# A change to a kernel

A Trainium2 kernel in raw Bass. Each change is traced through the code before it is run; then its result is given, and at the end why.

## The inputs

From the reference program:

~~~python
D_MODEL = 1024
BATCH = 1
SEQ = 512
DEPTH = 1
DEC_BATCH = 8
DEC_SEQ = 1
PAST_LEN = 1024
PAGE_SIZE = 128
POOL_WIDTH = 256
POOL_WINDOWS = (2, 4, 8, 16)
POOL_GROUPS = len(POOL_WINDOWS)
POOL_GROUP_DIM = POOL_WIDTH // POOL_GROUPS
POOL_BUF = max(POOL_WINDOWS) - 1
ATTN_HEADS = 6
HEAD_DIM = 64
ATTN_WIDTH = ATTN_HEADS * HEAD_DIM
DILATED = ((128, 1), (512, 4), (2048, 16))
ATTN_REACH = max(w for w, _ in DILATED)
ATTN_BLOCK = 128
CONV_WIDTH = D_MODEL - POOL_WIDTH - ATTN_WIDTH
CONV_KERNEL = 31
CONV_BUF = CONV_KERNEL - 1
MIX_WIDTH = POOL_WIDTH + ATTN_WIDTH + CONV_WIDTH
IN_PROJ_WIDTH = POOL_WIDTH + 3 * ATTN_WIDTH + 2 * CONV_WIDTH
N_EXPERTS = 32
TOP_K = 4
D_EXPERT = D_MODEL
SWIGLU_ALPHA = 1.702
SWIGLU_LIMIT = 7.0
MOE_BLOCK = 128
DEEPNORM_ALPHA = (2 * DEPTH) ** 0.25
DEEPNORM_BETA = (8 * DEPTH) ** -0.25
LN_EPS = 1e-5
kernel_name = "hymba_pool_dilated_conformer_moe_step"
~~~

The reference program's inputs, by name, type and shape:

~~~text
x_prompt: float32 [1, 512, 1024]
x_sample: float32 [8, 1, 1024]
state_pool: float32 [1, 8, 15, 256]
state_conv: float32 [1, 8, 30, 384]
cache_attn_k: float32 [1, 8, 1024, 6, 64]
cache_attn_v: float32 [1, 8, 1024, 6, 64]
w_in: float32 [1, 1024, 2176]
pool_w: float32 [1, 4, 64, 64]
pool_scale: float32 [1, 256]
conv_w: float32 [1, 31, 384]
conv_b: float32 [1, 384]
conv_ln_g: float32 [1, 384]
conv_ln_b: float32 [1, 384]
w_o: float32 [1, 1024, 1024]
ln1_g: float32 [1, 1024]
ln1_b: float32 [1, 1024]
router_w: float32 [1, 1024, 32]
router_b: float32 [1, 32]
expert_w_in: float32 [1, 32, 1024, 2048]
expert_b_in: float32 [1, 32, 2048]
expert_w_out: float32 [1, 32, 1024, 1024]
expert_b_out: float32 [1, 32, 1024]
ln2_g: float32 [1, 1024]
ln2_b: float32 [1, 1024]
~~~

## The kernel

This version passes the check below. Parts that the changes do not touch are left out, as marked.

~~~python
import math
from contextlib import ExitStack
import numpy as np
import concourse.bass as bass
from concourse import mybir
F32 = mybir.dt.float32
BF16 = mybir.dt.bfloat16
F16 = mybir.dt.float16
I32 = mybir.dt.int32
U32 = mybir.dt.uint32
ALU = mybir.AluOpType
ACT = mybir.ActivationFunctionType
AX = mybir.AxisListType
P = 128
D = 1024
KT = D // P
SEQ = 512
NS = 8
R = SEQ + NS
HALF = R // 2
NT = SEQ // P
POOLW, ATTW, CONVW = 256, 384, 384
# ... lines 23 to 30 left out
NE, TOPK = 32, 4
FF = 1024
FT = FF // P
ALPHA_N = 2.0 ** 0.25
EPS = 1e-5
SW_ALPHA, SW_LIMIT = 1.702, 7.0
MASKED = -1e30
FEW = P // 2
GS = 32
NQ = 4
QC = D // NQ
JG = 5
JR = JG * GS
MAXR = -(-R // GS)
# ... lines 45 to 53 stand in the diff
def _columns(widths):
    at, out = 0, {}
    for name, w in widths:
        out[name] = (at, at + w)
        at += w
    return out, at
CONST, NCONST = _columns([
    ("ident", P), ("tri", P), ("ones", P), ("mean", P), ("invw", 2), ("cnt", 2 * PBUF), ("wmask", 2 * PBUF),
    ("spread", NH * NS), ("headof", NH), ("sbias", 2 * P + 1), ("gather", NS),
    ("diag", NH * NS), ("quarter", 1), ("part", NT + 1), ("tile0", NT + 1), ("exp", NE),
    ("over", MAXN), ("job", 1), ("step", MAXR - 1), ("id32", GS), ("tie", NE), ("tie1", 1), ("place", NE)])
# ... lines 65 to 76 left out
def constants():
# ... lines 78 to 84 left out
    put("tri", (p[:, None] < p[None, :]))
# ... lines 86 to 97 left out
    put("gather", b[:, None] == np.arange(NS))
    hb = np.arange(NH * NS)
    put("diag", (h[:, None] == hb // NS) & (b[:, None] == hb % NS))
    put("quarter", p[:, None] // GS)
    put("part", np.tile(NQ * p[:, None], (1, NT + 1)))
    put("tile0", np.tile(NQ * P * np.arange(NT + 1), (P, 1)))
    put("exp", np.tile(np.arange(NE), (P, 1)))
    put("over", np.tile(JR * np.arange(MAXN), (P, 1)))
    put("job", p[:, None])
    put("step", np.tile(GS * np.arange(1, MAXR), (P, 1)))
# ... lines 108 to 111 left out
    put("id32", (p[:, None] % GS == np.arange(GS)) & (p[:, None] < 3 * NE))
    return c
def empty_lists():
    return np.tile(np.array([NQ * PAD0, 0.0], np.float32), (GS, NE * MAXQ, 1))
# ... lines 116 to 125 left out
class Chain:
    def __init__(self, eng, sem, base=0):
        self.eng, self.sem, self.base, self.n = eng, sem, base, 0
    def mark(self, ins):
        self.n += 1
        ins.then_inc(self.sem, 1)
        return self.n
    def wait(self, n=None):
        self.eng.wait_ge(self.sem, self.base + (self.n if n is None else n))
    def do(self, ins):
        self.mark(ins)
        self.wait()
def layer(nc, xT, x_prompt, x_sample, pool_prefix, conv_prefix, state_pool, state_conv, cache_k, cache_v,
# ... lines 139 to 141 left out
    x1_dram = nc.dram_tensor("x1_rows", [R, D], F32).ap()
    acc_dram = nc.dram_tensor("acc_rows", [R, D], F32).ap()
    lists_dram = nc.dram_tensor("list_rows", [GS, NE * MAXQ, 2], F32).ap()
    with ExitStack() as outer:
        def keep(name, shape, dt=F32):
            return outer.enter_context(nc.sbuf_tensor(name, shape, dt))
        def sem(name):
            return outer.enter_context(nc.semaphore(name))
        ring = keep("ring", [P, UNITS, 2048])
# ... lines 151 to 157 stand in the diff
            return cst[0:rows, lo:hi]
        unit_in = [sem(f"unit_in{u}") for u in range(UNITS)]
        lists_in = sem("lists_in")
        def load_unit(eng, e, j):
            src = e_in[bass.ds(e, 1), j] if j < KT else e_out[bass.ds(e, 1), j - KT]
            eng.dma_start(ring[:, j], src.rearrange("o p n -> p (o n)")).then_inc(unit_in[j], 16)
        first_block(nc, locals())
        moe_block(nc, locals())
def first_block(nc, o):
    xT, x_prompt, x_sample, w_in, w_o, cache_k, cache_v, state_pool, state_conv = (
        o[k] for k in "xT x_prompt x_sample w_in w_o cache_k cache_v state_pool state_conv".split())
    ring, lists, lists_in, jobs, count, brow, C, load_unit = (
        o[k] for k in "ring lists lists_in jobs count brow C load_unit".split())
    x1_dram, acc_dram, lists_dram = o["x1_dram"], o["acc_dram"], o["lists_dram"]
    flat = ring[:, :, :].rearrange("p c n -> p (c n)")
    win = flat[:, 0:KT * PROJ]
    ATTN_IN = POOLW + 3 * ATTW
    wtile = win.rearrange("p (t k n) -> p t k n", k=KT, n=P)
    def tiles_of(lo, hi):
        first = (lo - ATTN_IN) // P if lo >= ATTN_IN else (2 * CONVW + lo) // P
        return slice(first, first + (hi - lo) // P)
# ... lines 179 to 183 left out
    assert pt0 <= KT * 2 * CONVW
    pt = flat[:, pt0:pt0 + 2 * NT * SEQ].rearrange("p (u j q) -> p u j q", u=2, j=NT)
    wo0 = pt0 + 2 * NT * SEQ
    wo = flat[:, wo0:wo0 + KT * D].rearrange("p (k n) -> p k n", k=KT)
    kc0 = 6 * 4096 - NS * 2 * ATTW
    assert wo0 + KT * D <= kc0 and KT * PROJ <= kc0
    kc = flat[:, kc0:].rearrange("p (b t f) -> p b t f", b=NS, t=2)
    vc = kc
    with ExitStack() as ctx:
        def sb(name, shape, dt=F32):
            return ctx.enter_context(nc.sbuf_tensor(name, shape, dt))
        def bsem(name):
            return ctx.enter_context(nc.semaphore(name))
        xt = sb("xt", [P, KT, R])
        late = xt[:, :, :].rearrange("p k r -> p (k r)")
        l1g, l1b = late[:, 0:D], late[:, D:2 * D]
        x1t = late[:, 2 * D:4 * D].rearrange("p (u k r) -> p u k r", u=2, k=KT)
        mix = sb("mix", [P, KT, R])
# ... lines 202 to 213 left out
        x1 = conv[:, 0:2 * D].rearrange("p (u n) -> p u n", u=2)
        bout = conv[0:NE, 2 * D:3 * D]
        accs = [conv[:, 3 * D:4 * D], qT[:, :, :].rearrange("p i r -> p (i r)")[:, 0:D]]
        xtok = sb("xtok", [P, 2, D])
        ktok = xtok[:, 0, 0:2 * ATTW].rearrange("p (u f) -> p u f", u=2)
        ksam, qsam = xtok[0:NS, 1, 0:ATTW], xtok[0:NS, 1, ATTW:2 * ATTW]
        chan = sb("chan_sb", [P, NCHAN])
        pw = sb("pw", [P, 2, P])
        ppre = sb("ppre", [P, 2, NS, PBUF])
        cpre = sb("cpre", [P, 3, NS, CBUF])
        rw = sb("rw", [P, KT, NE])
        rb = sb("rb", [1, NE])
        st = sb("st", [NS + CBUF, POOLW + CONVW])
        ssc = up[:, 1, 2 * P:2 * P + 2 * NH * NS].rearrange("p (t c) -> p t c", t=2)
# ... lines 228 to 234 stand in the diff
        beats = late[0:NE, 2 * D + 28 * NE:2 * D + 29 * NE]
        own = late[0:NE, 2 * D + 29 * NE:2 * D + 29 * NE + 4]
        jw = late[0:1, 2 * D + 30 * NE:2 * D + 30 * NE + NWORD]
        btok = xtok[:, :, :].rearrange("p u n -> p (u n)")
        col48 = sb("col48", [NH * NS, 8])
        ps48 = sb("ps48", [P, 2, NH * NS])
        dg48 = sb("dg48", [NH * NS, NH * NS])
        dnew = sb("dnew", [NS, NH, NS])
        sn = sb("sn", [NS, NH])
# ... lines 244 to 263 left out
        spots = sb("spots", [P, NT + 1, TOPK], I32)
# ... lines 265 to 273 left out
        bT = [ctx.enter_context(nc.psum_tensor(f"bT{i}", [P, 512], F32)) for i in range(2)]
# ... lines 275 to 322 left out
        g_ready = bsem("gates_ready")
# ... lines 324 to 335 left out
        fields_ready = bsem("fields_ready")
        fields_turned = bsem("fields_turned")
        dve = bsem("dve_chain")
# ... lines 339 to 352 left out
        def _(sp):
# ... lines 354 to 407 left out
            sp.dma_start(bout, o["e_bout"][0]).then_inc(ld["bout"], 16)
            stepped(sp, "pv2")
            sp.wait_ge(exp_done, nsteps)
            sp.wait_ge(normed, nsteps)
            for j in range(4):
                load_unit(sp, 0, j)
            stepped(sp, f"wo{NT}")
            for j in range(4, UNITS):
                load_unit(sp, 0, j)
# ... lines 417 to 424 stand in the diff
            nc.gpsimd.memset(u[:, :, 0:CBUF], 0.0).then_inc(zeroed, 1)
            nc.gpsimd.memset(up[:, :, 0:PBUF], 0.0).then_inc(zeroed, 1)
            nc.gpsimd.memset(memb[:, :, :], 0.0).then_inc(zeroed, 1)
            nc.gpsimd.memset(gates[:, :, :], 0.0).then_inc(zeroed, 1)
            nc.gpsimd.memset(chosen4[:, :, :], 0.0).then_inc(zeroed, 1)
            for part in range(3):
                gp.dma_start(btok[part * NE:(part + 1) * NE], o["e_brow"]).then_inc(ld["brow"], 16)
            gp.wait_ge(zeroed, 5)
            sp_ch = Chain(gp, split)
            sp_ch.do(nc.gpsimd.memset(brow[:, :, :, :], 0.0))
            gp.wait_ge(ld["brow"], 48)
            by_quarter = lambda lo, hi: btok[lo:hi].rearrange("p (a c n) -> p c a n", a=2, c=NQ)
            def keep_high(lo, hi):
                for c in range(NQ):
                    sp_ch.mark(nc.gpsimd.tensor_copy(brow[lo:hi, c], by_quarter(lo, hi)[:, c]))
                sp_ch.wait()
            def take_off(lo, hi):
                for c in range(NQ):
# ... lines 443 to 451 left out
            gp.sem_inc(brow_ready, 1)
            def load_rows(i):
                src = x_prompt[0, i * P:(i + 1) * P] if i < NT else x_sample[:, 0]
                gp.dma_start(xtok[0:rows(i), i % 2], src).then_inc(ld[f"xr{i % 2}"], 16)
            def list_rows(i):
                gp.wait_ge(placed_in_lists, i + 1)
                if i == 0:
                    gp.wait_ge(copied, 48)
                for k in range(TOPK):
                    nc.gpsimd.indirect_dma_start(
                        out=lists_dram.rearrange("s q c -> (s q) c"),
                        out_offset=bass.IndirectOffsetOnAxis(ap=spots[0:rows(i), i, k:k + 1], axis=0),
                        in_=pairs[0:rows(i), i, k], in_offset=None,
                        bounds_check=GS * NE * MAXQ - 1, oob_is_err=False).then_inc(listed, 16)
            for n in range(nsteps):
                gp.wait_ge(s_recip, n + 1)
                w = (n % NT + 1) * P
                if n == NS + 2:
                    gp.wait_ge(k_stored[0], 48)
                    gp.wait_ge(k_stored[1], 32)
                    gp.wait_ge(sn_done, 1)
# ... lines 473 to 476 left out
            gp.wait_ge(conv_out, 1)
            gp.wait_ge(ld["l1"], 32)
            for i in range(NT):
                m = rows(i)
                gp.wait_ge(x_scaled, i + 1)
# ... lines 482 to 489 left out
        def _(a):
# ... lines 491 to 494 left out
            a.dma_start(lists_dram, o["lists0"]).then_inc(copied, 16)
# ... lines 496 to 502 left out
            def evac(name, dst, src, scale=1.0, func=ACT.Copy):
# ... lines 504 to 516 left out
            nc.scalar.activation(st[0:PBUF + NS, 0:POOLW], bank("states")[0:PBUF + NS, 0, 0:POOLW], ACT.Copy
# ... lines 518 to 540 left out
            for n in range(nsteps + 4):
# ... lines 542 to 553 left out
                if n >= 4:
# ... lines 555 to 562 left out
                    nc.scalar.activation(pt[:, h % 2, 0:i + 1, i * P:(i + 1) * P],
                                         bT[m % 2][:, 0:(i + 1) * P].rearrange("p (j q) -> p j q", q=P),
                                         ACT.Copy).then_inc(pt_done, 1)
# ... lines 566 to 571 left out
            nc.scalar.activation(ps48[:, :, :], bank("probs")[:, 0, 0:2 * NH * NS].rearrange("p (t c) -> p t c", t=2),
                                 ACT.Copy).then_inc(act, 1)
# ... lines 574 to 583 left out
            def gates_turned(i):
                a.wait_ge(gT_done, i + 1)
                nc.scalar.activation(gT[:, 0:rows(i)], bS[1][0:NE, 0:rows(i)], ACT.Copy).then_inc(gT_ready, 1)
            for i in range(NT + 1):
# ... lines 588 to 590 left out
                for q in range(2):
                    a.wait_ge(x1T_done, 2 * i + q + 1)
                    nc.scalar.activation(x1t[:, i % 2, 4 * q:4 * q + 4, 0:m],
                                         bT[q][:, 0:4 * m].rearrange("p (k r) -> p k r", k=4), ACT.Copy
                                         ).then_inc(x1T_ready, 1)
                if i == 2:
                    a.wait_ge(sy_done, 3)
                    sy = bS[1][:, SY0:SY0 + 3 * 2 * NS].rearrange("p (g b j) -> p g b j", g=3, j=2)
                    nc.scalar.activation(mix[0:HD, 2:5, SEQ:R], sy[0:HD, :, :, 0], ACT.Copy).then_inc(act, 1)
                    nc.scalar.activation(mix[HD:P, 2:5, SEQ:R], sy[HD:P, :, :, 1], ACT.Copy).then_inc(sy_read, 1)
# ... lines 601 to 617 left out
        def _(pe):
# ... lines 619 to 622 left out
            def project(name, lo, waits):
# ... lines 624 to 626 left out
                for h in range(2):
                    if name == "gate0":
                        pe.wait_ge(ld["xt2" if h else "xt"], 16)
                    for k in range(KT):
                        mm = nc.tensor.matmul(b[:, h, 0:HALF], wtile[:, tiles_of(lo, lo + P).start, k],
                                              xt[:, k, h * HALF:(h + 1) * HALF], start=k == 0, stop=k == KT - 1)
# ... lines 633 to 681 left out
            def project_v(i):
                b = begin(f"v{i}")
                for k in range(KT):
                    mm = nc.tensor.matmul(b[0:rows(i), 0, 0:ATTW], xt[:, k, i * P:i * P + rows(i)],
                                          wtile[:, tiles_of(POOLW + 2 * ATTW, POOLW + 3 * ATTW), k],
                                          start=k == 0, stop=k == KT - 1)
# ... lines 688 to 693 left out
            def spread_query(s):
                b = begin(f"qb{s}")
                nc.tensor.matmul(b[:, 0, 0:ATTW], C("ident", NS)[:, s:s + 1].broadcast_to([NS, P]), qsam, start=True, stop=True
# ... lines 697 to 712 left out
            def sample_probs():
# ... lines 714 to 718 left out
                nc.tensor.matmul(b[0:NS, 1, 0:NH * NS], C("gather", NH * NS), dg48[:, :], start=True, stop=True
# ... lines 720 to 743 left out
            def turn(n):
# ... lines 745 to 748 left out
                for j in range(i + 1):
                    mm = nc.tensor.transpose(bT[n % 2][:, j * P:(j + 1) * P], pr[:, n % 3, j * P:(j + 1) * P],
# ... lines 751 to 772 left out
            def out_proj(i):
                b = begin(f"wo{i}")
                if i < NT:
                    for h in range(2):
                        for k in range(KT):
                            mm = nc.tensor.matmul(b[:, h], mix[:, k, i * P:(i + 1) * P],
                                                  wo[:, k, h * 512:(h + 1) * 512], start=k == 0, stop=k == KT - 1)
                else:
                    for k in range(KT):
                        for h in range(2):
                            mm = nc.tensor.matmul(b[h * FEW:h * FEW + NS, h], mix[:, k, SEQ:R],
                                                  wo[:, k, h * 512:(h + 1) * 512], start=k == 0, stop=k == KT - 1)
                mm.then_inc(pe_step, 1)
            def router(i):
                m = rows(i)
                pe.wait_ge(x1_ready, i + 1)
                for q in range(2):
                    if i >= 1:
                        pe.wait_ge(x1T_ready, 2 * i - 1 + q)
                    for k in range(4):
                        mm = nc.tensor.transpose(bT[q][:, k * m:(k + 1) * m], x1[0:m, i % 2, (4 * q + k) * P:(4 * q + k + 1) * P],
# ... lines 794 to 801 left out
                for k in range(KT):
                    if k % 4 == 0:
                        pe.wait_ge(x1T_ready, 2 * i + k // 4 + 1)
                    mm = nc.tensor.matmul(bS[0][0:m, 0:NE], x1t[:, i % 2, k, 0:m], rw[:, k], start=False,
                                          stop=k == KT - 1)
# ... lines 807 to 815 left out
            def expert_bias(i):
                m = rows(i)
                pe.wait_ge(g_ready, i + 1)
# ... lines 819 to 850 left out
                mm = nc.tensor.matmul(bS[0][0:NE, (NT + 3) * NE:(NT + 3) * NE + 1], memb[0:rows(j), j],
                                      trib[0:rows(j), 1, 0:1], start=j == 0, stop=j == NT)
            mm.then_inc(counted, 1)
            pe.wait_ge(placed_ready, 1)
            nc.tensor.matmul(bS[0][:, (NT + 4) * NE:(NT + 6) * NE], C("ones", NE),
                             placed.rearrange("p k e -> p (k e)"), start=True, stop=True).then_inc(ordered, 1)
            for i in (NT - 1, NT):
                expert_bias(i)
            pe.wait_ge(fields_ready, 1)
# ... lines 860 to 865 stand in the diff
            V = nc.vector
            ch = Chain(d, dve)
            d.wait_ge(zeroed, 5)
            def glu(i):
                stepped(d, f"a{i}")
                emptied(d, f"gate{i}")
                V.tensor_tensor(halves(u[:, i, CBUF:]), bank(f"a{i}")[:, :, 0:HALF], halves(sig[:, i]), ALU.mult
                                ).then_inc(freed(f"a{i}"), 1)
            def conv_taps(i, lo, hi):
# ... lines 875 to 898 left out
            for i in range(3):
                ch.mark(V.tensor_tensor(pre[:, i], cpre[:, i], taps[:, i, 0:CBUF].unsqueeze(1).broadcast_to([P, NS, CBUF]),
# ... lines 901 to 907 left out
            for i in range(3):
                ins = V.tensor_scalar(cy[:, i, SEQ:R], conv8[:, i], chn("cb")[:, i:i + 1], None, ALU.add)
                (ch.mark(ins) if i < 2 else ins.then_inc(conv_done, 1))
            emptied(d, "pool1")
            ch.do(V.tensor_tensor(scr[:, :, 0:SEQ], up[:, :, PBUF:PBUF + SEQ], up[:, :, PBUF - 1:PBUF - 1 + SEQ], ALU.add))
            def double(lo, i, src, dst, w):
                p = slice(lo, P)
# ... lines 915 to 931 left out
            for i in range(2):
                ch.mark(V.tensor_tensor(pre[:, i], ppre[:, i], wm[:, i].unsqueeze(1).broadcast_to([P, NS, PBUF]), ALU.mult))
# ... lines 934 to 936 left out
            for i in range(2):
                ins = V.scalar_tensor_tensor(scr2[:, i, SEQ:R], pool8[:, i], C("invw")[:, i:i + 1],
                                             up[:, i, PBUF + SEQ:], ALU.mult, ALU.subtract)
                (ch.mark(ins) if i == 0 else ins.then_inc(pool_d, 1))
            stepped(d, "mean")
            d.wait_ge(conv_done, 1)
            for i in range(3):
                ins = V.tensor_tensor(halves(cy[:, i]), halves(cy[:, i]), bank("mean")[:, :, 0:HALF], ALU.subtract)
                (ch.mark(ins) if i < 2 else ins.then_inc(freed("mean"), 1))
# ... lines 946 to 948 left out
            def sample_scores(s):
# ... lines 950 to 952 left out
                ins = V.tensor_tensor(prod, kc[:, s], bank(f"qb{s}")[:, 0, 0:ATTW].unsqueeze(1).broadcast_to([P, 2, ATTW]),
                                      ALU.mult)
                ins.then_inc(freed(f"qb{s}"), 1)
# ... lines 956 to 970 left out
            for i in range(3):
                ins = V.tensor_tensor(mix[:, 5 + i], cy[:, i], sig[:, i], ALU.mult)
                (ch.mark(ins) if i < 2 else ins.then_inc(conv_out, 1))
# ... lines 974 to 1000 left out
            for n in range(nsteps + 1):
                if n < NS:
                    ins = sample_scores(n)
                    ins.then_inc(scored, 1) if n == NS - 1 else ch.mark(ins)
# ... lines 1005 to 1060 left out
            def route(i):
# ... lines 1062 to 1069 left out
                ch.do(V.tensor_tensor(oh4[0:m], C("exp", m).unsqueeze(1).broadcast_to([m, TOPK, NE]),
                                      chosen4[0:m, i].unsqueeze(2).broadcast_to([m, TOPK, NE]), ALU.is_equal))
# ... lines 1072 to 1077 left out
                ch.do(V.tensor_tensor(og4[0:m], oh4[0:m], pairs[0:m, i, :, 1].unsqueeze(2).broadcast_to([m, TOPK, NE]),
                                      ALU.mult))
                V.tensor_reduce(gates[0:m, i], og4[0:m].rearrange("p k e -> p e k"), AX.X, ALU.add
                                ).then_inc(g_ready, 1)
            def place_in_lists(lo, hi):
                n, first = hi - lo, (lo + 1) % 2
                two = slice(first, first + n)
# ... lines 1085 to 1088 left out
                for i in range(lo, hi):
                    V.tensor_tensor(ranked[:, i - lo], oh2[:, first + i - lo],
                                    ranks[:, i - lo].unsqueeze(1).broadcast_to([P, TOPK, NE]), ALU.mult
# ... lines 1092 to 1095 left out
                ch.do(V.tensor_tensor(past[:, 0:n * TOPK],
                                      C("step").unsqueeze(1).broadcast_to([P, n * TOPK, MAXR - 1]),
                                      flat4(rank4[:, 0:n]).unsqueeze(2).broadcast_to([P, n * TOPK, MAXR - 1]), ALU.is_le))
                ch.mark(V.scalar_tensor_tensor(flat4(spot[:, 0:n]), flat4(rank4[:, 0:n]), float(GS),
                                               flat4(chosen4[:, lo:hi]), ALU.mult, ALU.add))
                ch.do(V.tensor_reduce(flat4(wraps[:, 0:n]), past[:, 0:n * TOPK], AX.X, ALU.add))
                ch.do(V.tensor_scalar(flat4(wraps[:, 0:n]), flat4(wraps[:, 0:n]), 1.0 - GS * NE * MAXQ, None, ALU.mult))
                V.scalar_tensor_tensor(flat4(spots[:, lo:hi]), flat4(spot[:, 0:n]), float(MAXQ), flat4(wraps[:, 0:n]),
# ... lines 1104 to 1115 left out
            ch.mark(V.tensor_tensor(pairs[:, :, :, 0], C("part").unsqueeze(2).broadcast_to([P, NT + 1, TOPK]),
                                    C("tile0").unsqueeze(2).broadcast_to([P, NT + 1, TOPK]), ALU.add))
            V.tensor_copy(trib[:, 0], C("tri")).then_inc(bf_ready, 1)
            V.tensor_copy(trib[:, 1], C("ones")).then_inc(bf_ready, 1)
            def job_table():
# ... lines 1121 to 1124 left out
                ch.mark(V.scalar_tensor_tensor(key, bS[0][0:NE, (NT + 2) * NE:(NT + 3) * NE], float(NE), C("tie", NE),
                                               ALU.mult, ALU.add))
                ch.mark(V.tensor_copy(own[:, 2:3], column))
                ch.do(V.scalar_tensor_tensor(mine, column, float(NE), C("tie1", NE), ALU.mult, ALU.add))
# ... lines 1129 to 1136 left out
                ch.do(V.tensor_tensor(above, row(COUNT).unsqueeze(2).broadcast_to([P, NE, MAXN]),
                                      C("over").unsqueeze(1).broadcast_to([P, NE, MAXN]), ALU.is_gt))
                ch.do(V.tensor_reduce(row(SUM), above, AX.X, ALU.add))
                ch.do(V.tensor_scalar(row(SUM), row(SUM), 1.0, None, ALU.max))
                a, b, w = SUM, SUM2, 1
                while w < NE:
                    ch.mark(V.tensor_copy(tab[:, b, 0:w], tab[:, a, 0:w]))
                    ch.do(V.tensor_tensor(tab[:, b, w:], tab[:, a, w:], tab[:, a, 0:NE - w], ALU.add))
                    a, b, w = b, a, 2 * w
                ch.mark(V.tensor_copy(count[:, :], tab[0:1, a, NE - 1:NE]))
                ch.do(V.tensor_scalar(row(PASSED), row(a), C("job"), None, ALU.is_le))
# ... lines 1148 to 1153 stand in the diff
                ch.mark(V.tensor_tensor(row(EXPERT), row(HERE), row(EXPERT), ALU.mult))
                ch.mark(V.tensor_scalar(fields[:, 2:3], fields[:, 5:6], float(MAXN - 1), None, ALU.min))
                ch.do(V.tensor_tensor(row(HERE), row(HERE), row(COUNT), ALU.mult))
                ch.mark(V.tensor_reduce(fields[:, 1:2], row(EXPERT), AX.X, ALU.add))
                ch.do(V.tensor_reduce(fields[:, 6:7], row(HERE), AX.X, ALU.add))
                ch.do(V.scalar_tensor_tensor(fields[:, 5:6], fields[:, 2:3], -float(JR), fields[:, 6:7],
# ... lines 1160 to 1173 stand in the diff
                by3 = size[:, 0:3 * (NWORD + 1)].rearrange("p (w i) -> p w i", i=3)
                word = jw[:, 0:NWORD]
                ch.do(V.scalar_tensor_tensor(word, by3[:, 1:, 0], 8.0, by3[:, 0:NWORD, 2], ALU.mult, ALU.add))
# ... lines 1177 to 1183 stand in the diff
            for i in range(NT + 1):
                route(i)
                if i < NT - 1:
                    place_in_lists(i, i + 1)
                    acc_start(i)
                    ln1(i + 2)
            place_in_lists(NT - 1, NT + 1)
            d.wait_ge(counted, 1)
            job_table()
# ... lines 1193 to 1195 left out
            ch.wait()
def moe_block(nc, o):
    ring, lists, lists_in, brow, jobs, count, C, sem, load_unit, unit_in = (
        o[k] for k in "ring lists lists_in brow jobs count C sem load_unit unit_in".split())
    x1_dram, acc_dram = o["x1_dram"], o["acc_dram"]
    x1_quarters = x1_dram.rearrange("r (c n) -> (r c) n", n=QC)
    acc_quarters = acc_dram.rearrange("r (c n) -> (r c) n", n=QC)
    with ExitStack() as ctx:
        def sb(name, shape, dt=F32):
# ... lines 1205 to 1214 stand in the diff
        chosen = sb("chosen", [P, GS], BF16)
        idx4 = sb("idx4", [P, AHEAD, JG], I32)
        gate4 = sb("gate4", [P, AHEAD, JG])
        l2g = sb("l2g", [P, D])
        l2b = sb("l2b", [P, D])
        fin = sb("fin", [P, NT + 1, D])
        zeros = sb("zeros", [P, 1], BF16)
        bn2 = sb("bn2", [P, 2, 2, 6])
        mv2 = sb("mv2", [P, NT + 1, 5])
        pu = ctx.enter_context(nc.psum_tensor("pu", [P, JG, 2, QC], F32))
        rest = ctx.enter_context(nc.psum_tensor("rest", [P, 3, 512], F32))
        flat = rest[:, :, :].rearrange("p b n -> p (b n)")
        py = flat[:, 0:JG * QC].rearrange("p (j n) -> p j n", n=QC)
        up_done = bsem("up_done")
        down_done = bsem("down_done")
        pu_read = bsem("pu_read")
        g_ready = bsem("gate_in_sbuf")
        sig_done = bsem("sigmoid_done")
        h_ready = bsem("hidden_ready")
        hid_ready = bsem("hidden_turned")
        chosen_ready = bsem("chosen_ready")
        named = bsem("named")
        gathered = bsem("gathered")
        turned = bsem("rows_turned")
        y_done = bsem("y_done")
        y_free = bsem("y_free")
        scattered = bsem("scattered")
        gathers = bsem("gathers_begun")
        xq_zero = bsem("xq_zero")
# ... lines 1244 to 1258 left out
        def job_count(eng):
            return eng.value_load(count[0:1, 0:1], min_val=NE, max_val=MAXJ)
        block = ctx.enter_context(nc.Block())
        @block.sync
        def _(sp):
            def expert_of(b):
                return sp.value_load(jobs[0:1, 3, bass.ds(b, 1)], min_val=0, max_val=NE - 1)
            first = expert_of(1)
            for k in range(KT):
                sp.wait_ge(up_done, k + 1)
# ... lines 1269 to 1271 left out
            last = job_count(sp)
            with sp.Fori(1, MAXJ) as u:
                with sp.If(u + 1 < last):
                    e = expert_of(u + 1)
                    for k in range(KT):
                        sp.wait_ge(up_done, KT * u + k + 1)
                        load_unit(sp, e, k)
                with sp.Else():
                    sp.nop()
# ... lines 1281 to 1287 stand in the diff
            sp.wait_ge(sums_done, 1)
            for i in (0, 2, 4):
                load_sums(sp, i)
            for i in range(NT + 1):
                sp.wait_ge(y_ready, i + 1)
                dst = o["y_prompt"][0, i * P:(i + 1) * P] if i < NT else o["y_sample"][:, 0]
                sp.dma_start(dst, fin[0:rows(i), i]).then_inc(y_out, 16)
# ... lines 1295 to 1340 stand in the diff
                gp.wait_ge(scaled2, i + 1)
                nc.gpsimd.tensor_tensor(fin[0:m, i], fin[0:m, i], l2b[0:m], ALU.add).then_inc(y_ready, 1)
        @block.tensor
        def _(pe):
            def quarter(c):
                return slice(c * GS, (c + 1) * GS)
            def each_group(groups, f, j=0):
                if j + 1 < JG:
                    with pe.If(groups > j + 1):
                        each_group(groups, f, j + 1)
                return f(j)
            def up(groups, step):
                def bias(j):
                    for c in range(NQ):
                        nc.tensor.matmul(pu[quarter(c), j], chosen[:, :], brow[:, c],
                                         start=True, stop=False, skip_group_check=True)
                def unit(k, j):
                    w = ring[:, k].rearrange("p (a n) -> p a n", a=2)
                    for c in range(NQ):
                        mm = nc.tensor.matmul(pu[quarter(c), j], xgT[:, j, k], w[:, :, c * QC:(c + 1) * QC],
                                              start=False, stop=k == KT - 1, skip_group_check=True)
                    return mm
                each_group(groups, bias)
                for k in range(KT):
                    pe.wait_ge(unit_in[k], 16 * step)
                    each_group(groups, lambda j: unit(k, j)).then_inc(up_done, 1)
            def down(groups, step):
                def unit(q, j):
                    w = ring[:, KT + q].rearrange("p (f n) -> p f n", f=2)
                    for f in range(2):
                        for c in range(NQ):
                            mm = nc.tensor.matmul(py[quarter(c), j], hid[:, j, 2 * q + f],
                                                  w[:, f, c * QC:(c + 1) * QC],
                                                  start=False, stop=q == FT // 2 - 1 and f == 1, skip_group_check=True)
# ... lines 1375 to 1378 left out
                for q in range(FT // 2):
                    pe.wait_ge(unit_in[KT + q], 16 * step - 16)
                    each_group(groups, lambda j: unit(q, j)).then_inc(down_done, 1)
            last = job_count(pe)
            with pe.Fori(0, NWORD) as w:
                word = pe.value_load(jobs[0:1, 0, bass.ds(w, 1)], min_val=0, max_val=8 ** 4 - 1)
                with pe.Fori(0, 3) as i:
                    step = 3 * w + i + 1
                    sizes = word >> (3 * i)
                    with pe.If(step <= last):
                        pe.wait_ge(turned, step)
                        pe.wait_ge(chosen_ready, step)
                        pe.wait_ge(pu_read, step)
                        up((sizes >> 3) & 7, step)
                    with pe.Else():
                        pe.nop()
                    with pe.If(step > 1):
                        with pe.If(step <= last + 1):
                            pe.wait_ge(hid_ready, step)
                            pe.wait_ge(y_done, step)
                            down(sizes & 7, step)
                        with pe.Else():
                            pe.nop()
                    with pe.Else():
                        pe.nop()
        @block.scalar
        def _(a):
            def sigmoid(u):
                a.wait_ge(g_ready, u + 1)
# ... lines 1408 to 1417 stand in the diff
            sigmoid(0)
            last = job_count(a)
            with a.Fori(1, MAXJ) as u:
                with a.If(u < last):
                    sigmoid(u)
                    results(u - 1)
                with a.Else():
                    a.nop()
            results(last - 1)
# ... lines 1427 to 1439 left out
                                         scale=mv2[0:m, i - 1, 2:3]).then_inc(normed2, 1)
        @block.vector
        def _(d):
            V = nc.vector
            ch = Chain(d, dve)
            def choose(e):
                V.tensor_copy(chosen[:, :], C("id32")[:, bass.ds(e, 1)].broadcast_to([P, GS])).then_inc(chosen_ready, 1)
            def name_rows(at, u, block):
                at_job = bass.ds(block * JG, JG)
# ... lines 1449 to 1497 stand in the diff
                m = rows(i)
                d.wait_ge(acc_in[i], 16)
                for h in range(2):
                    fc.mark(V.bn_stats(bn2[0:m, i % 2, h], fin[0:m, i, h * 512:(h + 1) * 512]))
                fc.wait()
                fc.do(V.bn_aggr(mv2[0:m, i, 0:2], bn2[0:m, i % 2].rearrange("p h s -> p (h s)")))
                V.tensor_scalar(mv2[0:m, i, 1:2], mv2[0:m, i, 1:2], EPS, None, ALU.add).then_inc(var2, 1)
            def shift(i):
# ... lines 1506 to 1521 left out
_OUTS = [(1, SEQ, D), (NS, 1, D), (1, 1, PBUF, POOLW), (1, 1, CBUF, CONVW), (1, 1, SEQ, NH, HD), (1, 1, SEQ, NH, HD),
         (1, NS, PBUF, POOLW), (1, NS, CBUF, CONVW), (1, NS, 1, NH, HD), (1, NS, 1, NH, HD)]
def lay_out(inputs):
# ... lines 1525 to 1534 left out
    return {
        "xT": tiles(x.T, KT),
# ... lines 1537 to 1541 left out
        "w_in": tiles(g["w_in"][0], KT).reshape(P, KT, PROJ // P, P).swapaxes(1, 2), "pool_w": blocks, "chan": np.concatenate(per_channel, 1), "w_o": g["w_o"],
        "ln1_g": g["ln1_g"][0], "ln1_b": g["ln1_b"][0],
        "router_w": tiles(g["router_w"][0], KT), "router_b": g["router_b"],
        "e_in": np.ascontiguousarray(np.swapaxes(g["expert_w_in"][0].reshape(NE, NQ, KT, GS, 2 * FF), 1, 2)
                                     ).reshape(NE, KT, P, 2 * FF), "e_brow": g["expert_b_in"][0],
        "e_out": np.ascontiguousarray(np.transpose(g["expert_w_out"][0].reshape(NE, NQ, FT // 2, 2, GS, D),
                                                   (0, 2, 1, 4, 3, 5))).reshape(NE, FT // 2, P, 2 * D),
# ... lines 1549 to 1566 left out
~~~

## The check

Each version is built for the chip and then run in the instruction-level simulator with its race detector on. The run must end, and the outputs must be finite and agree with the reference within bounds. A version can fail by a data race, a semaphore race, a deadlock, NaN or inf, wrong values, a read of memory that it has not written, or a refusal by the build. The simulator fills memory that was never written with NaN and refuses most reads of bytes that still belong to an earlier tile. The race detector takes semaphore waits and drains, with what follows from them, as order. Queue order serves between TensorE's matmuls and transposes, except in the row-tile case below; on another engine it does not order a compute instruction's write after an earlier compute instruction's read, whatever the distance. It also counts as data races, when nothing orders them, two engines on one PSUM bank and 32-partition quadrant, reads included; two matmuls from different row tiles of one tiling mode into one bank and quadrant; and two Pool instructions in which different Q7 cores both read or both write the same 16 partitions, the cores being counted from each operand's start partition. A wait on an engine's compute instruction covers its earlier compute instructions. Most reads of SBUF or PSUM bytes last written under another tensor's name are refused, padding included.

## Change 1, to the kernel above

~~~diff
--- before.py
+++ after.py
@@ -45,9 +45,9 @@
 MAXN = -(-R // JR)
 MAXQ = JG * MAXN
 MAXJ = NE + (TOPK * R - NE) // JR
-NJT = MAXJ + 4
+NJT = MAXJ + 8
 NWORD = -(-(MAXJ + 1) // 3)
-AHEAD = 4
+AHEAD = 6
 UNITS = 12
 PAD0 = R + 4
 ORDER = (0, 30, 10, 9, 15, 11, 22, 1, 25, 21, 24, 7, 18, 5, 17, 14, 23, 2, 28, 19, 4, 16, 12, 26, 8, 20, 3, 27, 6, 29, 13, 31)
@@ -151,7 +151,7 @@
         cst = keep("cst", [P, NCONST])
         lists = keep("lists", [P, NE * MAXQ, 2])
         brow = keep("brow", [P, NQ, 2, QC], BF16)
-        jobs = keep("jobs", [1, 4, NJT], I32)
+        jobs = keep("jobs", [1, 6, NJT], I32)
         count = keep("job_count", [1, 1], I32)
         def C(name, rows=P):
             lo, hi = CONST[name]
@@ -228,7 +228,7 @@
         s48 = sb("s48", [NH * NS, 2 * P + 1])
         tab = late[:, 2 * D:2 * D + 12 * NE].rearrange("p (k e) -> p k e", e=NE)
         above = late[:, 3 * D:3 * D + NE * MAXN].rearrange("p (e t) -> p e t", t=MAXN)
-        fields = late[:, 2 * D + 12 * NE:2 * D + 12 * NE + 8]
+        fields = late[:, 2 * D + 12 * NE:2 * D + 12 * NE + 9]
         more = late[:, 2 * D + 13 * NE:2 * D + 13 * NE + JG - 1]
         jf = late[0:1, 2 * D + 14 * NE:2 * D + 14 * NE + 3 * P].rearrange("p (k b) -> p k b", k=3)
         placed = late[0:NE, 2 * D + 26 * NE:2 * D + 28 * NE].rearrange("p (k e) -> p k e", e=NE)
@@ -417,8 +417,7 @@
             sp.wait_ge(stored, 16 * (NT + 1 + 4))
             sp.wait_ge(copied, 48)
             sp.wait_ge(listed, 16 * TOPK * (NT + 1))
-            for c in range(NQ):
-                sp.dma_start(lists[c * GS:(c + 1) * GS], lists_dram).then_inc(lists_in, 16)
+            sp.dma_start(lists[:, :, :], lists_dram.unsqueeze(0).broadcast_to([NQ, GS, NE * MAXQ, 2])).then_inc(lists_in, 16)
         @block.gpsimd
         def _(gp):
             ch = Chain(gp, pool)
@@ -860,6 +859,7 @@
             for k in range(3):
                 mm = nc.tensor.matmul(bT[0][0:1, k * P:(k + 1) * P], fields[:, k:k + 1], C("ident"),
                                       start=True, stop=True)
+            mm = nc.tensor.matmul(bT[0][0:1, 3 * P:4 * P], fields[:, 0:1], C("tri"), start=True, stop=True)
             mm.then_inc(fields_turned, 1)
         @block.vector
         def _(d):
@@ -1148,6 +1148,7 @@
                 ch.mark(V.tensor_reduce(fields[:, 3:4], row(PASSED), AX.X, ALU.add))
                 ch.do(V.tensor_tensor(row(BASE), row(PASSED), row(a), ALU.mult))
                 ch.mark(V.tensor_reduce(fields[:, 4:5], row(BASE), AX.X, ALU.max))
+                ch.mark(V.tensor_scalar(fields[:, 8:9], fields[:, 3:4], float(NE), None, ALU.is_lt))
                 ch.do(V.tensor_scalar(fields[:, 7:8], fields[:, 3:4], float(NE - 1), None, ALU.min))
                 ch.mark(V.tensor_tensor(fields[:, 5:6], C("job"), fields[:, 4:5], ALU.subtract))
                 ch.do(V.tensor_scalar(row(HERE), C("exp"), fields[:, 7:8], None, ALU.is_equal))
@@ -1160,14 +1161,17 @@
                                              ALU.mult, ALU.add))
                 ch.do(V.tensor_scalar(more, C("step")[:, 0:JG - 1], fields[:, 5:6], None, ALU.is_lt))
                 ch.do(V.tensor_reduce(fields[:, 3:4], more, AX.X, ALU.add))
-                V.tensor_scalar(fields[:, 0:1], fields[:, 3:4], 1.0, None, ALU.add).then_inc(fields_ready, 1)
+                V.tensor_scalar(fields[:, 0:1], fields[:, 3:4], 1.0, fields[:, 8:9], ALU.add, ALU.mult
+                                ).then_inc(fields_ready, 1)
             def job_rows():
+                ch.do(V.memset(jobs[:, :, :], 0))
                 d.wait_ge(fields_turned, 1)
+                ch.mark(V.tensor_copy(jobs[:, 4, :], bT[0][0:1, 3 * P:3 * P + NJT]))
+                ch.mark(V.tensor_copy(jobs[:, 5, :], bT[0][0:1, 0:NJT]))
                 ch.mark(V.memset(jf[:, 0, 0:1], 0.0))
                 ch.mark(V.tensor_copy(jf[:, 0, 1:P], bT[0][0:1, 0:P - 1]))
                 ch.do(V.tensor_copy(jf[:, 1:3], bT[0][0:1, P:3 * P].rearrange("p (k b) -> p k b", k=2)))
                 size, exp, nth = (jf[:, k] for k in range(3))
-                ch.mark(V.memset(jobs[:, :, :], 0))
                 ch.do(V.scalar_tensor_tensor(nth, exp, float(MAXN), nth, ALU.mult, ALU.add))
                 ch.mark(V.tensor_copy(jobs[:, 2, :], nth[:, 0:NJT]))
                 ch.mark(V.tensor_copy(jobs[:, 3, :], exp[:, 0:NJT]))
@@ -1177,7 +1181,7 @@
                 ch.do(V.scalar_tensor_tensor(word, word, 8.0, by3[:, 0:NWORD, 1], ALU.mult, ALU.add))
                 ch.mark(V.scalar_tensor_tensor(jobs[:, 0, 0:NWORD], word, 8.0, by3[:, 0:NWORD, 0],
                                                ALU.mult, ALU.add))
-                ch.mark(V.scalar_tensor_tensor(jobs[:, 1, 0:NJT], exp[:, 1:NJT + 1], float(NE * MAXN), nth[:, 2:NJT + 2],
+                ch.mark(V.scalar_tensor_tensor(jobs[:, 1, 0:NJT], exp[:, 1:NJT + 1], float(NE * MAXN), nth[:, 3:NJT + 3],
                                                ALU.mult, ALU.add))
             ln1(0)
             ln1(1)
@@ -1205,10 +1209,10 @@
             return ctx.enter_context(nc.sbuf_tensor(name, shape, dt))
         def bsem(name):
             return ctx.enter_context(nc.semaphore(name))
-        xq = sb("xq", [P, JG, QC])
+        xq = sb("xq", [P, 2, JG, QC])
         xgT = sb("xgT", [P, JG, KT, GS])
         hid = sb("hid", [P, JG, FT, GS])
-        y = sb("y", [P, JG, QC])
+        y = sb("y", [P, 2, JG, QC])
         gg = sb("gg", [P, JG, QC])
         uu = sb("uu", [P, JG, QC])
         ss = sb("ss", [P, JG, QC])
@@ -1281,7 +1285,7 @@
                 with sp.If(u < last):
                     e = expert_of(u)
                     for q in range(FT // 2):
-                        sp.wait_ge(down_done, FT // 2 * u + q + 1 - FT // 2)
+                        sp.wait_ge(down_done, FT // 2 * u + q + 1)
                         load_unit(sp, e, KT + q)
                 with sp.Else():
                     sp.nop()
@@ -1295,46 +1299,70 @@
             sp.wait_ge(y_out, 16 * (NT + 1))
         @block.gpsimd
         def _(gp):
-            nc.gpsimd.memset(xq[:, :, :], 0.0).then_inc(xq_zero, 1)
+            nc.gpsimd.memset(xq[:, :, :, :], 0.0).then_inc(xq_zero, 1)
             gp.wait_ge(xq_zero, 1)
-            def gather(c):
-                for j in range(JG):
+            def size_of(b):
+                return gp.value_load(jobs[0:1, 5, b], min_val=0, max_val=JG)
+            def before(b):
+                return gp.value_load(jobs[0:1, 4, b], min_val=1, max_val=JG * MAXJ)
+            def each_group(groups, f, j=0):
+                f(j)
+                if j + 1 < JG:
+                    with gp.If(groups > j + 1):
+                        each_group(groups, f, j + 1)
+            def gather(u, groups):
+                def rows_of(j):
                     nc.gpsimd.indirect_dma_start(
-                        out=xq[:, j], out_offset=None, in_=x1_quarters,
-                        in_offset=bass.IndirectOffsetOnAxis(ap=idx4[:, c, j:j + 1], axis=0),
+                        out=xq[:, u % 2, j], out_offset=None, in_=x1_quarters,
+                        in_offset=bass.IndirectOffsetOnAxis(ap=idx4[:, u % AHEAD, j:j + 1], axis=0),
                         bounds_check=NQ * R - 1, oob_is_err=False).then_inc(gathered, 16)
-            def scatter(c):
-                for j in range(JG):
+                each_group(groups, rows_of)
+            def scatter(u, groups):
+                def rows_of(j):
                     nc.gpsimd.indirect_dma_start(
-                        out=acc_quarters, out_offset=bass.IndirectOffsetOnAxis(ap=idx4[:, c, j:j + 1], axis=0),
-                        in_=y[:, j], in_offset=None, compute_op=ALU.add,
+                        out=acc_quarters, out_offset=bass.IndirectOffsetOnAxis(ap=idx4[:, u % AHEAD, j:j + 1], axis=0),
+                        in_=y[:, u % 2, j], in_offset=None, compute_op=ALU.add,
                         bounds_check=NQ * R - 1, oob_is_err=False).then_inc(scattered, 16)
-            gp.sem_inc(y_free, 2)
-            for u in range(3):
+                each_group(groups, rows_of)
+            gp.sem_inc(y_free, 3)
+            for u in range(4):
+                size = size_of(slice(u, u + 1))
                 gp.wait_ge(named, u + 1)
                 if u >= 1:
-                    gp.wait_ge(turned, u)
-                gather(u)
+                    done = before(slice(u, u + 1))
+                    gp.wait_ge(gathered, 16 * done)
+                    gp.sem_inc(gathers, 1)
+                if u >= 2:
+                    gp.wait_ge(turned, u - 1)
+                gather(u, size)
+            size = size_of(slice(0, 1))
             gp.wait_ge(y_done, 3)
-            scatter(0)
+            scatter(0, size)
             last = job_count(gp)
-            with gp.Fori(0, MAXJ // AHEAD) as t:
+            with gp.Fori(0, -(-MAXJ // AHEAD)) as t:
                 for i in range(1, AHEAD + 1):
                     u = AHEAD * t + i
-                    with gp.If(u < last):
-                        gp.wait_ge(named, u + 3)
+                    with gp.If(u + 3 < last):
+                        done, size = before(bass.ds(u + 3, 1)), size_of(bass.ds(u + 3, 1))
+                        gp.wait_ge(named, u + 4)
+                        gp.wait_ge(gathered, 16 * done)
                         gp.wait_ge(turned, u + 2)
                         gp.sem_inc(gathers, 1)
-                        gather((i + 2) % AHEAD)
-                        gp.wait_ge(scattered, 16 * JG * u)
+                        gather(i + 3, size)
+                    with gp.Else():
+                        gp.nop()
+                    with gp.If(u < last):
+                        done, size = before(bass.ds(u, 1)), size_of(bass.ds(u, 1))
+                        gp.wait_ge(scattered, 16 * done)
                         gp.sem_inc(y_free, 1)
                         gp.wait_ge(y_done, u + 3)
                         gp.sem_inc(gathers, 1)
-                        scatter(i % AHEAD)
+                        scatter(i, size)
                     with gp.Else():
                         gp.nop()
-            gp.wait_ge(gathered, 16 * JG * (last + 2))
-            gp.wait_ge(scattered, 16 * JG * last)
+            done = before(bass.ds(last, 1))
+            gp.wait_ge(gathered, 16 * done)
+            gp.wait_ge(scattered, 16 * done)
             gp.sem_inc(sums_done, 1)
             for i in range(NT + 1):
                 m = rows(i)
@@ -1408,10 +1436,10 @@
                 nc.scalar.activation(ss[:, :, :], gg[:, :, :], ACT.Sigmoid, scale=SW_ALPHA).then_inc(sig_done, 1)
             def results(u):
                 a.wait_ge(y_free, u + 2)
-                a.wait_ge(down_done, FT // 2 * u + FT // 2)
+                a.wait_ge(down_done, FT // 2 * u + FT)
                 ring4 = gate4[:, :, :].rearrange("p q j -> p (q j)")
                 for j in range(JG):
-                    ins = nc.scalar.activation(y[:, j], py[:, j], ACT.Copy,
+                    ins = nc.scalar.activation(y[:, bass.ds(u % 2, 1), j].rearrange("p o n -> p (o n)"), py[:, j], ACT.Copy,
                                                scale=ring4[:, bass.ds((u % AHEAD) * JG + j, 1)])
                 ins.then_inc(y_done, 1)
             a.sem_inc(y_done, 2)
@@ -1449,49 +1477,56 @@
                 gate, idx = (t[:, bass.ds(u % AHEAD, 1)].rearrange("p o j -> p (o j)") for t in (gate4, idx4))
                 at.mark(V.tensor_copy(gate, lists[:, at_job, 1]))
                 V.tensor_scalar(idx, lists[:, at_job, 0], C("quarter"), None, ALU.add).then_inc(named, 1)
-            def turn_rows(u):
-                d.wait_ge(gathered, 16 * JG * (u + 1))
+            def through(b):
+                return d.value_load(jobs[0:1, 4, b], min_val=1, max_val=JG * MAXJ)
+            def turn_rows(half, groups):
+                d.wait_ge(gathered, 16 * groups)
                 V.transpose(xgT[:, :, :, :].rearrange("p j k s -> p (j k s)"),
-                            xq[:, :, :].rearrange("p j n -> p (j n)")).then_inc(turned, 1)
+                            xq[:, half].rearrange("p j n -> p (j n)")).then_inc(turned, 1)
             d.sem_inc(hid_ready, 1)
             d.sem_inc(pu_read, 1)
+            d.sem_inc(down_done, FT // 2)
             ch.mark(V.memset(zeros[:, :], 0.0))
             choose(0)
-            d.wait_ge(lists_in, 16 * NQ)
+            d.wait_ge(lists_in, 16)
             name_rows(ch, 0, 0)
-            second = d.value_load(jobs[0:1, 2, 1:2], min_val=0, max_val=NE * MAXN - 1)
-            name_rows(ch, 1, second)
+            for u in (1, 2):
+                name_rows(ch, u, d.value_load(jobs[0:1, 2, u:u + 1], min_val=0, max_val=NE * MAXN - 1))
             ch.mark(V.memset(pu[:, :, :, :], 0.0))
             ch.mark(V.memset(py, 0.0))
-            turn_rows(0)
+            turn_rows(0, through(slice(1, 2)))
             ch.wait()
             base, per_job = ch.n, 2
             last = job_count(d)
-            with d.Fori(0, MAXJ) as u:
-                with d.If(u < last):
-                    at = Chain(d, dve, base + per_job * u)
-                    packed = d.value_load(jobs[0:1, 1, bass.ds(u, 1)], min_val=0, max_val=NE * NE * MAXN - 1)
-                    e = (packed >> 7) & (NE - 1)
-                    d.wait_ge(y_free, u + 1)
-                    name_rows(at, u + 2, packed & (NE * MAXN - 1))
-                    d.wait_ge(up_done, KT * u + KT)
-                    V.tensor_scalar(gg[:, :, :], pu[:, :, 0], SW_LIMIT, None, ALU.min).then_inc(g_ready, 1)
-                    d.wait_ge(hid_ready, u + 1)
-                    V.tensor_scalar(uu[:, :, :], pu[:, :, 1], SW_LIMIT, -SW_LIMIT, ALU.min, ALU.max).then_inc(pu_read, 1)
-                    choose(e)
-                    turn_rows(u + 1)
-                    d.wait_ge(pu_read, u + 2)
-                    d.wait_ge(g_ready, u + 1)
-                    at.do(V.scalar_tensor_tensor(uu[:, :, :], uu[:, :, :], 1.0, gg[:, :, :], ALU.add, ALU.mult))
-                    d.wait_ge(sig_done, u + 1)
-                    V.tensor_tensor(uu[:, :, :], uu[:, :, :], ss[:, :, :], ALU.mult).then_inc(h_ready, 1)
-                    d.wait_ge(h_ready, u + 1)
-                    d.wait_ge(y_done, u + 2)
-                    V.transpose(hid[:, :, :, :].rearrange("p j f s -> p (j f s)"),
-                                uu[:, :, :].rearrange("p j n -> p (j n)")).then_inc(hid_ready, 1)
-                    assert at.n == per_job, at.n
-                with d.Else():
-                    d.nop()
+            with d.Fori(0, MAXJ // 2) as t:
+                for half in range(2):
+                    u = 2 * t + half
+                    with d.If(u < last):
+                        at = Chain(d, dve, base + per_job * u)
+                        packed = d.value_load(jobs[0:1, 1, bass.ds(u, 1)], min_val=0, max_val=NE * NE * MAXN - 1)
+                        e = (packed >> 7) & (NE - 1)
+                        groups = through(bass.ds(u + 2, 1))
+                        d.wait_ge(up_done, KT * u + KT)
+                        V.tensor_scalar(gg[:, :, :], pu[:, :, 0], SW_LIMIT, None, ALU.min).then_inc(g_ready, 1)
+                        d.wait_ge(hid_ready, u + 1)
+                        V.tensor_scalar(uu[:, :, :], pu[:, :, 1], SW_LIMIT, -SW_LIMIT, ALU.min, ALU.max
+                                        ).then_inc(pu_read, 1)
+                        choose(e)
+                        turn_rows(1 - half, groups)
+                        d.wait_ge(y_free, u + 1)
+                        name_rows(at, u + 3, packed & (NE * MAXN - 1))
+                        d.wait_ge(pu_read, u + 2)
+                        d.wait_ge(g_ready, u + 1)
+                        at.do(V.scalar_tensor_tensor(uu[:, :, :], uu[:, :, :], 1.0, gg[:, :, :], ALU.add, ALU.mult))
+                        d.wait_ge(sig_done, u + 1)
+                        V.tensor_tensor(uu[:, :, :], uu[:, :, :], ss[:, :, :], ALU.mult).then_inc(h_ready, 1)
+                        d.wait_ge(h_ready, u + 1)
+                        d.wait_ge(down_done, FT // 2 * u + FT // 2)
+                        V.transpose(hid[:, :, :, :].rearrange("p j f s -> p (j f s)"),
+                                    uu[:, :, :].rearrange("p j n -> p (j n)")).then_inc(hid_ready, 1)
+                        assert at.n == per_job, at.n
+                    with d.Else():
+                        d.nop()
             fc = Chain(d, sem("ln2_chain"))
             d.wait_ge(ln2_in, 32)
             def moments(i):
~~~

### Trace

1. Hunks in order.
- Constants: `NJT = MAXJ + 8`, `AHEAD = 6`. With R=520, JR=160: MAXN=4, MAXQ=20, MAXJ=32+2048//160=44, NJT=52, NWORD=15.
- `jobs` gets 6 rows, `fields` 9 columns.
- One broadcast DMA into `lists` replaces four.
- PE adds a matmul by `tri` into `bT[0]`, columns 384 to 511.
- Job table adds `fields[:, 8:9]`, a validity flag multiplied into the size.
- `job_rows` moves the memset, fills rows 4 and 5, and row 1 uses `nth[:, 3:]`.
- `xq`, `y` get two halves.
- SP: `down_done` wait shifts by 4.
- Pool: gathers and scatters only the groups in use, three jobs ahead.
- ACT: `down_done` shift and `y` half.
- DVE: loop unrolled by two, `through`, `name_rows(u+3)` later, hid waits on `down_done`, `d.sem_inc(down_done, 4)`.

2. Space. `xq` and `y` add 5120 bytes each. Outer: ring 98304, cst 1102*4=4408, lists 5120, brow 4096, jobs 1248, near 113200. MoE: xq and y 20480, xgT and hid 10240, gg/uu/ss 15360, l2g/l2b 8192, fin 20480, small rest under 1000, near 75700. The total, about 189000, is far below 208 KiB. The first block grows only by 480 bytes of `jobs`; its total cannot be formed. PSUM is unchanged: 5 + 3 banks.

3. Lists DMA. The destination is [128, 640, 2] and the source [4, 32, 640, 2] with a zero-step leading dimension. Element counts agree at 163840, and the order matches partition c*32+s. A source may repeat, as the DMA page of the Trainium skill says. k falls to 4, but the semaphore still reaches 16, matching `d.wait_ge(lists_in, 16)`. Could the builder insist on equal ranks? The Trainium skill does not say; this stays a small build risk. The waits on `copied` and `listed` still precede it.

4. `fields` region: 2D+12*32 to +9, while `more` starts 32 columns on, so no overlap. `fields[:, 8:9]` reads column 3 after the `ch.do` on BASE, which covers the earlier reduce. The next `ch.do` completes column 8. Column 3 is overwritten only many waits later. For a job p >= last every cumulative count is <= p, so PASSED sums to 32 and the flag is 0. For p < last it is 1. The size is (n+1)*flag: immediate first scalar and pointer second, legal for the Vector engine.

5. New matmul: out[i] = sum over p<i of size[p], since `tri` is `p < i`. Columns 384 to 511 complete the 2 KiB bank. `start=True` clears bits, not data, so the first three results survive. All PE writes precede `fields_turned`, whose increment now sits on the last one. The values are small integers.

6. `job_rows`. `ch.do` memset finishes before the copies. Row 4 reads 384:436, row 5 reads 0:52, both PSUM to int32, lengths 52. Row 1: exp 1:53 and nth 3:55 lie within 128 columns. Packed is exp(u+1)*128 + nth(u+3), with nth <= 31*4+3=127, so the shift by 7 and mask by 127 decode correctly. For p >= last the expert is clamped by min 31 and nth by 3, so indices stay in range.

7. Name slots. `name_rows(u+3)` writes slot (u+3)%6, last used by job u-3. Its guard is `y_free >= u+1`. `y_free` starts at 3 and Pool trip k adds one after `scattered >= 16*before(k)`, so u+1 means k=u-2, hence scatters 0 to u-3 landed. That also follows `y_done` for results(u-3), so `gate4` is free. Jobs 0, 1, 2 occupy slots 0 to 2, and job 3 is written at u=0. `u % 6` on a register is no longer a power-of-two remainder; whether expressions lower it is not stated, though `%` was already accepted.

8. Gather. Prologue: job 1 waits for job 0's groups; job 2 also waits `turned >= 1`; job 3 waits `named >= 4`, `turned >= 2`. Half 1 was read by turn_rows(1), the second turn: closed by `gp.wait_ge(turned, u - 1)`. Middle, u=10: job 13 waits `turned >= 12`, turns of jobs 0 to 11; half 1 held job 11. Slots `i+3` with u=6t+i agree modulo 6 and 2. Could later gathers meet the DVE wait early? The DVE waits for all groups through job u+1; gather(u+2) starts only after every group before it has completed, so no.

9. Tail. For u=last-1, DVE waits through(last+1), the sum over jobs 0 to last; job last has size 0, so it equals the total already issued. It turns stale but initialised `xq`, and no gather remains. `before` of indices 1 and up is at least 1. Pool trips: 8*6=48 covers u to 43; guarded loads stay below index 52. DVE has 22*2=44 jobs.

10. `y`. results(u) writes half u%2 and waits `y_free >= u+2`, so k=u-1 and scatters 0 to u-2 landed. For u=0 and 1 the initial 3 serves; u=2 needs scatter 0. At the end y_free is last+2, enough for last+1. Scattering only the used groups matches `size`; the unused groups of `py` are initialised by `V.memset(py, 0.0)` and never scattered. Unused groups in `xq`, `pu` likewise hold finite old values.

11. `down_done`. Start 4, job u ends at 4u+8, as ACT waits. SP's load of unit q for job u waits 4+4(u-1)+q+1 = 4u+q+1, as written. DVE's hid transpose waits 4u+4, job u-1's last down matmul. Does the DVE increment race with PE's? PE's first down waits `hid_ready >= 2`, which comes from a DVE transpose after the sem_inc; ordered. The dropped `y_done` wait protected only hid on DVE; `py` reuse is still guarded by PE's own `pe.wait_ge(y_done, step)`.

12. Deadlock. DVE u=3 needs y_free 4: Pool trip 1, which needs named 5 and turned 3, both from DVE u=1, and scatter(0), which needs results(0). results(0) follows sigmoid(1), fed by DVE u=1, and down(0), fed by hid from DVE u=0. PE step 2 first needs turned 2, from u=0. In general DVE u depends on Pool trip u-2, which depends on DVE u-2. No cycle appears. `at.n` counts two marks per job, matching `per_job`.

13. Pool now holds about thirty value loads in nested branches; the register budget is not shown. This and the DMA rank difference are the build risks. The riskiest new access is gather(u+3) into the half that a transpose reads, closed by `gp.wait_ge(turned, u + 2)`. No fault was found in the counts, so the forecast is a pass.

Verdict before the run: it passes the check (chance of passing: 77 in 100).

### Result

The version passed the check. It also gave the right result on a Trainium2 chip.

## Why change 1 passed

A near version failed with a data race:

~~~text
RaceCondition: Single-core race (core 0)
WRITE(jobs) without proper synchronization with prior op WRITE(jobs) which is DVE instruction #447, but this WRITE is only synchronized with DVE instructions through #445.
Prior Instruction I-2359 : DVE Memset out=[dt.int32@jobs_set:[[312, 1], [1, 312]]] mode=Const constant=0  update:S[dve_chain]++1
Current Instruction I-2361 : DVE TensorCopy wait:S[fields_turned]>=1 out=[dt.int32@jobs_set+208:[[312, 1], [1, 52]]] in=[dt.float32@bT0_set+384:[[512, 1], [1, 52]]]  update:S[dve_chain]++1
~~~

From that version to this one:

~~~diff
--- before.py
+++ after.py
@@ -1165,5 +1165,5 @@
                                 ).then_inc(fields_ready, 1)
             def job_rows():
-                ch.mark(V.memset(jobs[:, :, :], 0))
+                ch.do(V.memset(jobs[:, :, :], 0))
                 d.wait_ge(fields_turned, 1)
                 ch.mark(V.tensor_copy(jobs[:, 4, :], bT[0][0:1, 3 * P:3 * P + NJT]))
@@ -1329,4 +1329,8 @@
                 size = size_of(slice(u, u + 1))
                 gp.wait_ge(named, u + 1)
+                if u >= 1:
+                    done = before(slice(u, u + 1))
+                    gp.wait_ge(gathered, 16 * done)
+                    gp.sem_inc(gathers, 1)
                 if u >= 2:
                     gp.wait_ge(turned, u - 1)
@@ -1340,6 +1344,7 @@
                     u = AHEAD * t + i
                     with gp.If(u + 3 < last):
-                        size = size_of(bass.ds(u + 3, 1))
+                        done, size = before(bass.ds(u + 3, 1)), size_of(bass.ds(u + 3, 1))
                         gp.wait_ge(named, u + 4)
+                        gp.wait_ge(gathered, 16 * done)
                         gp.wait_ge(turned, u + 2)
                         gp.sem_inc(gathers, 1)
~~~

The easiest place to break was `job_rows`. This version zeroes `jobs` first, then copies PSUM into rows 4 and 5 of it. In the passing kernel the memset was only marked, but `ch.do(V.scalar_tensor_tensor(nth, ...))` followed it, and its chain wait covered the memset before the first copy into `jobs`. Moving the memset up and adding the row copies loses that cover.

`ch.do(V.memset(jobs[:, :, :], 0))` restores it: `do` marks and then waits on `dve_chain`.

The near version had `ch.mark` there. Its only wait before the row 4 copy was `d.wait_ge(fields_turned, 1)`. That proves what PE had waited for, DVE work up to `fields_ready`, and nothing about the later memset. The message names exactly this pair: the Memset of `jobs_set`, 312 elements, and the TensorCopy at `jobs_set+208`, which is row 4 of 52 columns. The copy was ordered only through DVE instruction #445, and the memset is #447.

The deciding rule comes from the check's text and the message: two DVE writes to the same bytes need a wait or an explicit drain between them, and queue order does not serve. Whether a chip would lose the copy is not run; the Vector page measures same-engine reads after writes, not this pair of writes.

The trace in hindsight. The forecast was right. Step 6 decided it: "`ch.do` memset finishes before the copies" is the line whose absence made the near version fail. It stated the fact without asking what a mere mark would allow.

The recount agrees: MAXJ 44, NJT 52, `jobs` 1248 bytes, `cst` 1102 columns, `y_free` ending at last+2, two chain marks per job.

The result settles the doubts resting on builder behaviour: the unequal ranks of the `lists` DMA (step 3), `u % 6` on a register (step 7) and the Pool value loads (step 13) were all accepted. Step 2 left the first block's total open because its lines are left out; the build shows it fits.

To carry over. When a fill of a whole buffer is moved ahead of partial writes on the same VectorE queue, check that a wait on the increment of the fill or of a later VectorE compute instruction, or an explicit drain, stands before the first partial write; of VectorE's own work, a wait on another engine's semaphore covers only what that engine had itself waited for.
